# Sharing the low-part split of the normalised token stream between VectorE and GpSimd before the first expert gather

A Trainium2 kernel in raw Bass, reviewed for correctness before it was run.

## The reference

~~~python
import math
import jax, jax.numpy as jnp
from jax import lax
import numpy as np
D_MODEL = 2048
BATCH = 1
SEQ = 256
DEPTH = 1
CHUNK = 64
N_META = 16
LEFT_PAD = CHUNK - N_META
Q_BLOCK = 128
MLA_HEADS = 16
Q_LORA = 512
KV_LORA = 512
QK_NOPE = 128
QK_ROPE = 64
V_HEAD = 128
MLA_WIDTH = MLA_HEADS * V_HEAD
MLA_SCALE = (QK_NOPE + QK_ROPE) ** -0.5
RET_HEADS = 8
RET_DK = 256
RET_DV = 256
RET_WIDTH = RET_HEADS * RET_DV
ROPE_BASE = 10000.0
IN_SIZES = (Q_LORA, KV_LORA, QK_ROPE, RET_HEADS * RET_DK, RET_HEADS * RET_DK, RET_WIDTH, RET_WIDTH, D_MODEL, D_MODEL)
IN_WIDTH = sum(IN_SIZES)
N_GROUPS = 4
EXPERTS_PER_GROUP = 8
N_EXPERTS = N_GROUPS * EXPERTS_PER_GROUP
TOP_K = 2
D_FF_EXPERT = 512
MOE_BLOCK = 128
ALPHA = (2.0 * DEPTH) ** 0.25
BETA = (8.0 * DEPTH) ** -0.25
LN_EPS = 1e-5
kernel_name = 'hybrid_mla_retention_hmoe_deepnorm'
def layer_norm(x, g, b):
    xf = x.astype(jnp.float32)
    mu = jnp.mean(xf, -1, keepdims=True)
    var = jnp.mean(jnp.square(xf - mu), -1, keepdims=True)
    y = (xf - mu) * lax.rsqrt(var + LN_EPS) * g.astype(jnp.float32) + b.astype(jnp.float32)
    return y.astype(x.dtype)
def rms_norm(x, g):
    xf = x.astype(jnp.float32)
    y = xf * lax.rsqrt(jnp.mean(jnp.square(xf), -1, keepdims=True) + LN_EPS) * g.astype(jnp.float32)
    return y.astype(x.dtype)
def rope_tables(pos, dim):
    inv = ROPE_BASE ** (-jnp.arange(0, dim, 2, dtype=jnp.float32) / dim)
    ang = pos.astype(jnp.float32)[:, None] * inv[None, :]
    return jnp.cos(ang), jnp.sin(ang)
def apply_rope(x, cos, sin):
    xf = x.astype(jnp.float32)
    x1, x2 = jnp.split(xf, 2, axis=-1)
    return jnp.concatenate([x1 * cos - x2 * sin, x2 * cos + x1 * sin], axis=-1).astype(x.dtype)
def split_columns(t, sizes):
    outs, start = [], 0
    for s in sizes:
        outs.append(t[..., start:start + s])
        start += s
    return outs
def mla_branch(c_q, c_kv, k_r, w_uq, w_ukv, cq_g, ckv_g, cos, sin, valid, cid):
    bn, lp, _ = c_q.shape
    q = (rms_norm(c_q, cq_g) @ w_uq).reshape(bn, lp, MLA_HEADS, QK_NOPE + QK_ROPE)
    q_nope = q[..., :QK_NOPE]
    q_rope = apply_rope(q[..., QK_NOPE:], cos[:, None, :], sin[:, None, :])
    kv = (rms_norm(c_kv, ckv_g) @ w_ukv).reshape(bn, lp, MLA_HEADS, QK_NOPE + V_HEAD)
    k_nope, v = kv[..., :QK_NOPE], kv[..., QK_NOPE:]
    k_rope = apply_rope(k_r, cos, sin)
    nb = lp // Q_BLOCK
    def to_blocks(t):
        return t.reshape(bn, nb, Q_BLOCK, *t.shape[2:]).swapaxes(0, 1)
    def attend(args):
        qn, qr, qcid = args
        s = (jnp.einsum('bqhd,bkhd->bhqk', qn, k_nope) + jnp.einsum('bqhd,bkd->bhqk', qr, k_rope)).astype(jnp.float32) * MLA_SCALE
        mask = valid[None, :] & (cid[None, :] <= qcid[:, None])
        s = jnp.where(mask[None, None], s, -1e30)
        p = jax.nn.softmax(s, axis=-1).astype(v.dtype)
        return jnp.einsum('bhqk,bkhd->bqhd', p, v)
    o = lax.map(attend, (to_blocks(q_nope), to_blocks(q_rope), cid.reshape(nb, Q_BLOCK)))
    return o.swapaxes(0, 1).reshape(bn, lp, MLA_WIDTH)
def retention_branch(q, k, v, g, gn_g, cos, sin):
    bn, lp, _ = q.shape
    q = apply_rope(q.reshape(bn, lp, RET_HEADS, RET_DK), cos[:, None, :], sin[:, None, :]).astype(jnp.float32)
    k = apply_rope(k.reshape(bn, lp, RET_HEADS, RET_DK), cos[:, None, :], sin[:, None, :]).astype(jnp.float32) * (RET_DK ** -0.5)
    v = v.reshape(bn, lp, RET_HEADS, RET_DV).astype(jnp.float32)
    log_gamma = jnp.log(1.0 - 2.0 ** (-5.0 - jnp.arange(RET_HEADS, dtype=jnp.float32)))
    j = jnp.arange(CHUNK, dtype=jnp.float32)
    diff = j[:, None] - j[None, :]
    intra = jnp.where(diff[None] >= 0, jnp.exp(jnp.maximum(diff, 0.0)[None] * log_gamma[:, None, None]), 0.0)
    xi = jnp.exp((j + 1.0)[:, None] * log_gamma[None, :])
    zeta = jnp.exp((CHUNK - 1.0 - j)[:, None] * log_gamma[None, :])
    gamma_chunk = jnp.exp(CHUNK * log_gamma)
    nc = lp // CHUNK
    def chunks(t):
        return t.reshape(bn, nc, CHUNK, RET_HEADS, t.shape[-1]).swapaxes(0, 1)
    def step(state, inp):
        qc, kc, vc = inp
        s = jnp.einsum('bnhd,bmhd->bhnm', qc, kc) * intra[None]
        o = jnp.einsum('bhnm,bmhe->bnhe', s, vc) + jnp.einsum('bnhd,bhde->bnhe', qc, state) * xi[None, :, :, None]
        state = state * gamma_chunk[None, :, None, None] + jnp.einsum('bmhd,bmhe->bhde', kc * zeta[None, :, :, None], vc)
        return state, o
    state0 = jnp.zeros((bn, RET_HEADS, RET_DK, RET_DV), jnp.float32)
    _, o = lax.scan(step, state0, (chunks(q), chunks(k), chunks(v)))
    o = o.swapaxes(0, 1).reshape(bn, lp, RET_HEADS, RET_DV)
    mu = jnp.mean(o, -1, keepdims=True)
    var = jnp.mean(jnp.square(o - mu), -1, keepdims=True)
    o = ((o - mu) * lax.rsqrt(var + LN_EPS)).reshape(bn, lp, RET_WIDTH) * gn_g.astype(jnp.float32)
    return (jax.nn.silu(g.astype(jnp.float32)) * o).astype(g.dtype)
def mixer_stage(h, w_in, w_uq, w_ukv, cq_g, ckv_g, ret_gn_g, w_pa, w_pb, w_out):
    bn, length, _ = h.shape
    lp = -(-(LEFT_PAD + length) // Q_BLOCK) * Q_BLOCK
    hp = jnp.pad(h, ((0, 0), (LEFT_PAD, lp - LEFT_PAD - length), (0, 0)))
    proj = hp @ w_in
    c_q, c_kv, k_r, rq, rk, rv, rg, ga, gb = split_columns(proj, IN_SIZES)
    idx = jnp.arange(lp)
    cid = idx // CHUNK
    valid = (idx >= LEFT_PAD) & (idx < LEFT_PAD + length)
    pos = idx - LEFT_PAD
    cos_a, sin_a = rope_tables(pos, QK_ROPE)
    cos_b, sin_b = rope_tables(pos, RET_DK)
    o_a = mla_branch(c_q, c_kv, k_r, w_uq, w_ukv, cq_g, ckv_g, cos_a, sin_a, valid, cid)
    o_b = retention_branch(rq, rk, rv, rg, ret_gn_g, cos_b, sin_b)
    sl = slice(LEFT_PAD, LEFT_PAD + length)
    merged = jax.nn.sigmoid(ga[:, sl]) * (o_a[:, sl] @ w_pa) + jax.nn.sigmoid(gb[:, sl]) * (o_b[:, sl] @ w_pb)
    return merged @ w_out
def grouped_expert_ffn(xf, e_id, w1, w3, w2):
    n_tok, d = xf.shape
    n_assign = e_id.shape[0]
    n_blocks = -(-n_assign // MOE_BLOCK) + N_EXPERTS
    cap = n_blocks * MOE_BLOCK
    order = jnp.argsort(e_id)
    e_sorted = e_id[order]
    counts = jnp.bincount(e_id, length=N_EXPERTS)
    starts = jnp.cumsum(counts) - counts
    padded = (counts + MOE_BLOCK - 1) // MOE_BLOCK * MOE_BLOCK
    p_end = jnp.cumsum(padded)
    p_start = p_end - padded
    slot_sorted = (p_start[e_sorted] + jnp.arange(n_assign) - starts[e_sorted]).astype(jnp.int32)
    slot = jnp.zeros((n_assign,), jnp.int32).at[order].set(slot_sorted)
    tok_of_slot = jnp.full((cap,), n_tok, jnp.int32).at[slot].set(jnp.arange(n_assign, dtype=jnp.int32) // TOP_K)
    x_slots = jnp.concatenate([xf, jnp.zeros((1, d), xf.dtype)], axis=0)[tok_of_slot].reshape(n_blocks, MOE_BLOCK, d)
    blk_e = jnp.minimum(jnp.searchsorted(p_end, jnp.arange(n_blocks) * MOE_BLOCK, side='right'), N_EXPERTS - 1)
    def ffn(args):
        xb, e = args
        return (jax.nn.silu(xb @ w1[e]) * (xb @ w3[e])) @ w2[e]
    y = lax.map(ffn, (x_slots, blk_e)).reshape(cap, d)
    return y[slot]
def hier_moe(h, w_group, b_group, w_expert, b_expert, w1, w3, w2):
    bn, length, d = h.shape
    n_tok = bn * length
    xf = h.reshape(n_tok, d)
    tok = jnp.arange(n_tok)
    g_logits = (xf @ w_group).astype(jnp.float32)
    g_sel = jnp.argmax(g_logits + b_group.astype(jnp.float32), axis=-1)
    g_prob = jax.nn.softmax(g_logits, axis=-1)[tok, g_sel]
    e_logits = (xf @ w_expert).astype(jnp.float32).reshape(n_tok, N_GROUPS, EXPERTS_PER_GROUP)[tok, g_sel]
    e_bias = b_expert.astype(jnp.float32).reshape(N_GROUPS, EXPERTS_PER_GROUP)[g_sel]
    _, e_local = lax.top_k(e_logits + e_bias, TOP_K)
    e_w = jax.nn.softmax(jnp.take_along_axis(e_logits, e_local, axis=-1), axis=-1) * g_prob[:, None]
    e_id = (g_sel[:, None] * EXPERTS_PER_GROUP + e_local).reshape(-1).astype(jnp.int32)
    y = grouped_expert_ffn(xf, e_id, w1, w3, w2)
    out = jnp.einsum('nkd,nk->nd', y.reshape(n_tok, TOP_K, d), e_w.astype(y.dtype))
    return out.reshape(bn, length, d)
def setup_inputs(seed: int = 0) -> dict:
    key = jax.random.key(seed)
    ks = jax.random.split(key, 24)
    f32 = jnp.float32
    def nrm(k, shape, scale):
        return jax.random.normal(k, shape, f32) * scale
    return {
        'x': nrm(ks[0], (BATCH, SEQ, D_MODEL), 1.0),
        'meta': nrm(ks[1], (N_META, D_MODEL), 1.0),
        'ln_in_g': 1.0 + nrm(ks[2], (D_MODEL,), 0.02),
        'ln_in_b': nrm(ks[3], (D_MODEL,), 0.02),
        'w_in': nrm(ks[4], (DEPTH, D_MODEL, IN_WIDTH), D_MODEL ** -0.5),
        'w_uq': nrm(ks[5], (DEPTH, Q_LORA, MLA_HEADS * (QK_NOPE + QK_ROPE)), Q_LORA ** -0.5),
        'w_ukv': nrm(ks[6], (DEPTH, KV_LORA, MLA_HEADS * (QK_NOPE + V_HEAD)), KV_LORA ** -0.5),
        'cq_g': 1.0 + nrm(ks[7], (DEPTH, Q_LORA), 0.02),
        'ckv_g': 1.0 + nrm(ks[8], (DEPTH, KV_LORA), 0.02),
        'ret_gn_g': 1.0 + nrm(ks[9], (DEPTH, RET_WIDTH), 0.02),
        'w_pa': nrm(ks[10], (DEPTH, MLA_WIDTH, D_MODEL), BETA * MLA_WIDTH ** -0.5),
        'w_pb': nrm(ks[11], (DEPTH, RET_WIDTH, D_MODEL), BETA * RET_WIDTH ** -0.5),
        'w_out': nrm(ks[12], (DEPTH, D_MODEL, D_MODEL), BETA * D_MODEL ** -0.5),
        'ln1_g': 1.0 + nrm(ks[13], (DEPTH, D_MODEL), 0.02),
        'ln1_b': nrm(ks[14], (DEPTH, D_MODEL), 0.02),
        'w_group': nrm(ks[15], (DEPTH, D_MODEL, N_GROUPS), D_MODEL ** -0.5),
        'b_group': nrm(ks[16], (DEPTH, N_GROUPS), 0.01),
        'w_expert': nrm(ks[17], (DEPTH, D_MODEL, N_EXPERTS), D_MODEL ** -0.5),
        'b_expert': nrm(ks[18], (DEPTH, N_EXPERTS), 0.01),
        'w1': nrm(ks[19], (DEPTH, N_EXPERTS, D_MODEL, D_FF_EXPERT), D_MODEL ** -0.5),
        'w3': nrm(ks[20], (DEPTH, N_EXPERTS, D_MODEL, D_FF_EXPERT), D_MODEL ** -0.5),
        'w2': nrm(ks[21], (DEPTH, N_EXPERTS, D_FF_EXPERT, D_MODEL), BETA * D_FF_EXPERT ** -0.5),
        'ln2_g': 1.0 + nrm(ks[22], (DEPTH, D_MODEL), 0.02),
        'ln2_b': nrm(ks[23], (DEPTH, D_MODEL), 0.02),
    }
def reference(x, meta, ln_in_g, ln_in_b, w_in, w_uq, w_ukv, cq_g, ckv_g, ret_gn_g, w_pa, w_pb, w_out, ln1_g, ln1_b, w_group, b_group, w_expert, b_expert, w1, w3, w2, ln2_g, ln2_b):
    bn = x.shape[0]
    h = jnp.concatenate([jnp.broadcast_to(meta[None].astype(x.dtype), (bn, N_META, D_MODEL)), x], axis=1)
    h = layer_norm(h, ln_in_g, ln_in_b)
    for l in range(DEPTH):
        mix = mixer_stage(h, w_in[l], w_uq[l], w_ukv[l], cq_g[l], ckv_g[l], ret_gn_g[l], w_pa[l], w_pb[l], w_out[l])
        h = layer_norm(ALPHA * h + mix, ln1_g[l], ln1_b[l])
        ffn = hier_moe(h, w_group[l], b_group[l], w_expert[l], b_expert[l], w1[l], w3[l], w2[l])
        h = layer_norm(ALPHA * h + ffn, ln2_g[l], ln2_b[l])
    return h[:, N_META:]
_drawn_inputs = setup_inputs
def setup_inputs(seed=0):
    import zlib
    import numpy as np
    out = dict(_drawn_inputs(seed))
    spreads = {}
    factors = {'w_uq': 2.671,
     'cq_g': 8.0,
     'ckv_g': 8.0,
     'ret_gn_g': 32.166,
     'b_expert': 16.603,
     'ln2_g': 22.495,
     'ln2_b': 22.981,
     'b_group': 40.806}
    for name, (base, spread) in spreads.items():
        noise = np.random.default_rng([zlib.crc32(name.encode()), seed]).standard_normal(out[name].shape)
        drawn = base * np.exp(spread * noise) if base else spread * noise
        out[name] = __import__('jax').numpy.asarray(drawn.astype(out[name].dtype))
    for name, factor in factors.items():
        out[name] = (out[name] * factor).astype(out[name].dtype)
    return out
~~~

## The kernel before

This version passed the check below.

Parts that the change does not touch are left out, as marked.

~~~python
from contextlib import ExitStack
import concourse.bass as bass
from concourse import mybir
F32 = mybir.dt.float32
F32R = mybir.dt.float32r
I32 = mybir.dt.int32
U32 = mybir.dt.uint32
ALU = mybir.AluOpType
ACT = mybir.ActivationFunctionType
AXX = mybir.AxisListType.X
P = 128
D_MODEL = 2048
KD = D_MODEL // P
N_META = 16
SEQ = 256
TT = SEQ // P
LT = N_META + SEQ
X0, X1 = N_META, N_META + P
EPS = 1e-5
ALPHA = 2.0 ** 0.25
H_MLA, NOPE, ROPE, VH = 16, 128, 64, 128
RANK = 512
KR = RANK // P
MLA_SCALE = (NOPE + ROPE) ** -0.5
MLA_PAIRS = H_MLA // 2
H_RET, DK = 8, 256
RET_PAIRS = H_RET // 2
C_CQ, C_CKV, C_KR = 0, 512, 1024
LAT_BANK, SS_BANK, LAT_C0 = (0, 4), (6, 5), (N_META, 0)
C_RQ = C_KR + ROPE
C_RK, C_RV, C_RG = C_RQ + 2048, C_RQ + 4096, C_RQ + 6144
C_GA, C_GB = C_RQ + 8192, C_RQ + 10240
N_GROUPS, PER_GROUP = 4, 8
N_EXP = N_GROUPS * PER_GROUP
FF = 512
KF = FF // P
SLOTS = 64
ROUNDS = SEQ // SLOTS
U = 2048
RING1 = 4
RING2 = 8
HELD = 4
N_CKV = 0
N_CQ = N_CKV + 4
N_KR = N_CQ + 4
N_KV = N_KR + 1
N_Q = N_KV + MLA_PAIRS
N_GA = N_Q + MLA_PAIRS
N_PA = N_GA + 16
N_RET = N_PA + 16
N_GB = N_RET + 16 * RET_PAIRS
N_OUT = N_GB + 32
N_UNITS = N_OUT + 16
# ... lines 54 to 68 left out
def moe_trunk(nc, ins, out):
# ... lines 70 to 78 left out
    def sem(name):
        return ctx.enter_context(nc.semaphore(name))
    with ctx:
# ... lines 82 to 89 left out
        xme = place("xme", [N_META, D_MODEL], 149504)
        mrg = place("mrg", [P, TT, D_MODEL], 165888)
        cqh = place("cqh", [P, KR, LT], 165888, F32R)
        cql = place("cql", [P, KR, LT], 170240, F32R)
# ... lines 94 to 107 left out
        SEEN = [(t, slice(64 * c, 64 * (c + 1)), KT0 * t, KT0 * t + (KT0, KT1)[t] - 64 * (1 - c))
# ... lines 109 to 160 left out
        ps = ctx.enter_context(nc.psum_tensor("ps", [P, 8, 512], F32))
# ... lines 162 to 235 left out
        CONSTS = [(lng[:, :], ins["ln_in_g"]), (lnb[:, :], ins["ln_in_b"]), (ones[:, :], ins["ones"])]
        LATE = [(cg[:, 0, :], ins["cq_g"]), (cg[:, 1, :], ins["ckv_g"]), (rot[:, :], ins["rot"]),
                (cos_a[:, :], ins["cos_a"]), (sin_a[:, :], ins["sin_a"]), (cos_b[:, :], ins["cos_b"]),
                (sin_b[:, :], ins["sin_b"]), (gng[:, :], ins["ret_gn_g"])]
        N_CONST, N_LATE = len(CONSTS), len(LATE)
        XR = (10, 22)
        X_SPLIT = [sum(y not in XR for y in range(x)) for x in range(25)]
        PAIRS = N_EXP // 2
        SCRATCH_ROWS = 2 * SEQ
        OUTSIDE = 4 * SCRATCH_ROWS
        raw2 = place("raw2", [P, RING2, U], 0)
        wl2 = place("wl2", [P, RING2, U], 0, F32R)
        wh2 = place("wh2", [P, HELD, U], 65536, F32R)
        xh1 = place("xh1", [P, TT, KD, P], 98304, F32R)
        xl1 = place("xl1", [P, TT, KD, P], 114688, F32R)
        xg = place("xg", [P, 2, KD, 2, 2 * SLOTS], 131072, F32R)
        yt = place("yt", [P, KD, SEQ], 115712)
# ... lines 253 to 279 left out
        asg = place("asg", [P, TT, N_EXP], M0 + 10304)
        lg = place("lg", [P, TT, N_GROUPS + N_EXP], M0 + 10560)
        r1 = place("r1", [P, TT, N_EXP], M0 + 10848)
        r2 = place("r2", [P, TT, N_EXP], M0 + 11104)
        oh1 = place("oh1", [P, TT, N_EXP], M0 + 11360)
        rs = place("rs", [P, 24], M0 + 11616)
        oh2 = place("oh2", [P, TT, N_EXP], K0 + 4736)
        ohg = place("ohg", [P, TT, N_GROUPS], K0 + 4992)
        eg = place("eg", [P, TT, N_GROUPS], K0 + 5056)
        ex = place("ex", [P, TT, 2], K0 + 5120)
        gmask = place("gmask", [P, TT, N_GROUPS], K0 + 4608)
        slots2 = place("slots2", [P, 2 * SLOTS], K0 + 2560)
        before = place("before", [P, P], K0 + 3072)
        fold = place("fold", [P, SLOTS], K0 + 3584)
        order = place("order", [P, N_EXP], K0 + 3840)
        brt = place("brt", [P, N_GROUPS + N_EXP], K0 + 7616)
        nxf = place("nxf", [1, 4], K0 + 5664)
        nxi = place("nxi", [1, 4], K0 + 5696, I32)
        tokm = place("tokm", [P, TT], K0 + 5152)
        beyond = place("beyond", [P, 1], K0 + 5184)
        dest = place("dest", [P, 2], K0 + 5216, U32)
        wsc = place("wsc", [P, 2], K0 + 5248)
        gscr = nc.dram_tensor("gscr", (2, D_MODEL), F32).ap()
        yscr = nc.dram_tensor("yscr", (SCRATCH_ROWS, D_MODEL), F32).ap()
        s_c2 = sem("s_c2")
        s_tok = sem("s_tok")
        s_h1 = sem("s_h1")
        s_ws = sem("s_ws")
        s_wsp = sem("s_wsp")
        s_wsc = sem("s_wsc")
        s_co = sem("s_co")
        s_yt = sem("s_yt")
        s_ytc = sem("s_ytc")
        s_xh1 = sem("s_xh1")
        s_xl1 = sem("s_xl1")
        s_lg = sem("s_lg")
        s_r1 = sem("s_r1")
        s_r2 = sem("s_r2")
        s_asg = sem("s_asg")
        s_rank = sem("s_rank")
        s_mxr = sem("s_mxr")
        s_mxt = sem("s_mxt")
        s_nx = sem("s_nx")
        s_raw2 = [sem(f"s_raw2_{i}") for i in range(RING2)]
        s_wh2 = sem("s_wh2")
        s_wl2 = sem("s_wl2")
        s_used2 = sem("s_used2")
        s_ac = sem("s_ac")
        s_bc = sem("s_bc")
        s_pd = sem("s_pd")
        s_hm = sem("s_hm")
        s_sg = sem("s_sg")
        s_ha = sem("s_ha")
        s_hb = sem("s_hb")
        s_hp = sem("s_hp")
        s_hxh = sem("s_hxh")
        s_hxl = sem("s_hxl")
        s_pg = sem("s_pg")
        s_gt = sem("s_gt")
        s_xg = sem("s_xg")
        s_yc = sem("s_yc")
        s_yh = sem("s_yh")
        s_ye = [sem(f"s_ye{i}") for i in range(2)]
        s_scat = [sem(f"s_scat{i}") for i in range(2)]
        s_all = sem("s_all")
        s_y = [sem(f"s_y{i}") for i in range(2 * TT)]
        s_ln2 = sem("s_ln2")
        s_fin = sem("s_fin")
        s_next = sem("s_next")
# ... lines 349 to 368 left out
        G_AT = (4, 6, 8, 10, 16, 18, 20, 22)
        FIRST_BANK = (7, 6, 5, 4, 3, 2, 1, 7)
        G_FIRST = (8, 9, 10, 11, 16, 18, 20, 22)
        LAST_BANK = (0, 1, 6, 7)
        def sync_experts(sp):
            def load(turn, x, src):
# ... lines 375 to 380 left out
                else:
                    if n == RING2:
                        sp.wait_ge(s_h1, TT)
                        sp.wait_ge(s_lg, 1)
                        sp.dma_start(ln2g[:, :], ins["ln2_g"].broadcast_to([P, D_MODEL])).then_inc(s_ln2, 16)
                    done(sp, turn, x - RING2)
# ... lines 387 to 423 left out
            sp.dma_start(ln2b[:, :], ins["ln2_b"].broadcast_to([P, D_MODEL])).then_inc(s_ln2b, 16)
            rows_out = out[0].rearrange("(t p) d -> p t d", p=P)
            for i in range(2 * TT):
                sp.wait_ge(s_fin, i + 1)
                t, c = i // 2, slice(D_MODEL // 2 * (i % 2), D_MODEL // 2 * (i % 2 + 1))
                sp.dma_start(rows_out[:, t, c], acc[:, t, c]).then_inc(s_res, 16)
            sp.wait_ge(s_res, 16 * 2 * TT)
        def stage_constants(pool):
            pool.wait_ge(s_m, 9)
            for dst, src in ((ln1g[:, :], ins["ln1_g"].broadcast_to([P, D_MODEL])),
                             (ln1b[:, :], ins["ln1_b"].broadcast_to([P, D_MODEL])),
                             (wr[:, :, 0:N_GROUPS], ins["w_group"][0].rearrange("(k p) n -> p k n", p=P)),
                             (wr[:, :, N_GROUPS:], ins["w_expert"][0].rearrange("(k p) n -> p k n", p=P)),
                             (brt[:, 0:N_GROUPS], ins["b_group"].broadcast_to([P, N_GROUPS])),
                             (brt[:, N_GROUPS:], ins["b_expert"].broadcast_to([P, N_EXP])),
                             (slots2[:, :], ins["slots"]), (before[:, :], ins["before"]),
                             (fold[:, :], ins["fold"]), (order[:, :], ins["order"])):
                pool.dma_start(dst, src).then_inc(s_c2, 16)
            for dst, src in ((g1t, ins["ln1_g"]), (b1t, ins["ln1_b"])):
                pool.dma_start(dst[:, :], src.rearrange("a (k p) -> p (a k)", p=P),
                               allow_slow_non_contiguous=True).then_inc(s_c2, 16)
            nc.gpsimd.iota(tokm[:, :], [[P, TT]], -OUTSIDE, 1,
                           allow_small_or_imprecise_dtypes=True).then_inc(s_tok, 1)
        def pool_experts(pool):
            def scatter(filled, par):
                pool.wait_ge(s_h1, TT)
                pool.wait_ge(s_ye[par], filled)
                pool.indirect_dma_start(yscr[:, :], bass.IndirectOffsetOnAxis(dest[0:SLOTS, par:par + 1], 0),
                                        yall[0:SLOTS, par, :], None, bounds_check=SCRATCH_ROWS - 1,
                                        oob_is_err=False).then_inc(s_scat[par], 16)
            def pairs(first, end):
                with pool.Fori(first, end) as p:
                    scatter(p, 0)
                    scatter(p, 1)
            pairs(1, PAIRS + 1)
            pool.wait_ge(s_nx, 1)
            more = pool.value_load(nxi[0:1, 0:1], min_val=0, max_val=ROUNDS - 1)
            with pool.If(more > 0):
                pairs(PAIRS + 1, PAIRS * (more + 1) + 1)
            for par in range(2):
                pool.wait_ge(s_scat[par], 16 * PAIRS * (more + 1))
            nc.gpsimd.tensor_tensor(marks[:, 5:6], half[:, 0:1], half[:, 0:1], ALU.mult).then_inc(s_all, 1)
        def scalar_experts(act):
            def hi(turn, x):
                if x % 24 in XR:
                    return
                act.wait_ge(s_raw2[slot2(x)], landed2(turn, x))
                if isinstance(turn, int) and 24 * turn + x < HELD:
                    act.wait_ge(s_wused, N_UNITS)
                else:
                    done(act, turn, x - HELD)
                nc.scalar.activation(wh2[:, x % HELD, :], raw2[:, slot2(x), :], ACT.Copy).then_inc(s_wh2, 1)
            def gathered(g, par, q, bank=None):
                act.wait_ge(s_gt, 8 * g + q + 1)
                nc.scalar.activation(xg[:, par, 2 * q:2 * q + 2, :, :],
                                     ps[:, bank or 7 - q % 2, :].rearrange("p (k a c) -> p k a c", k=2, a=2),
                                     ACT.Copy).then_inc(s_xg, 1)
            def copy_up(turn, x, j, v):
                done(act, turn, x)
                need(act, s_hm, j)
                nc.scalar.activation(ab[:, v, :], ps[:, v, :], ACT.Copy).then_inc((s_ac, s_bc)[v], 1)
            def sigmoid(j):
                act.wait_ge(s_hm, j + 1)
                nc.scalar.activation(sg[:, :], ps[:, 6, 0:4 * SLOTS], ACT.Sigmoid).then_inc(s_sg, 1)
            def outputs(turn, x, j, par, before_):
                done(act, turn, x)
                need(act, s_scat[par], 16 * before_)
                nc.scalar.activation(yall[0:SLOTS, par, :].rearrange("p (b c) -> p b c", b=4), ps[0:SLOTS, 2:6, :],
                                     ACT.Copy, scale=wsc[0:SLOTS, par:par + 1]).then_inc(s_yc, 1)
# ... lines 493 to 549 left out
            for t in range(TT):
                act.wait_ge(s_h1, t + 1)
                nc.scalar.activation(xh1[:, t, :, :], mrg[:, t, :].rearrange("q (p k) -> q k p", k=KD),
                                     ACT.Copy).then_inc(s_xh1, 1)
            hi(0, 2)
            hi(0, 3)
            for q in range(8):
                gathered(0, 0, q, FIRST_BANK[q])
            one_round(0, early=weights_exp)
            act.wait_ge(s_nx, 1)
            more = act.value_load(nxi[0:1, 0:1], min_val=0, max_val=ROUNDS - 1)
            with act.If(more > 0):
                with act.Fori(0, more) as r:
                    one_round(PAIRS * (r + 1))
            act.wait_ge(s_acc, 1)
            nc.scalar.activation(yrow[:, 0, 0, :], acc[:, 0, :], ACT.Identity, accum_out=mv[:, 0, 0:1]).then_inc(s_sum, 1)
            act.wait_ge(s_mean, 1)
            nc.scalar.activation(yrow[:, 0, 1, :], acc[:, 0, :], ACT.Square, bias=negmu[:, 0:1],
                                 accum_out=mv[:, 0, 1:2]).then_inc(s_sq2, 1)
        def vector_experts(dve, own):
            for t in range(TT):
                s = nc.vector.bn_aggr(mv[:, t, :], bst[:, t, :, :].rearrange("p a b -> p (a b)"))
            own.after(s)
            nc.vector.tensor_scalar_add(var[:, 0:2], mv[:, 0:2, 1], EPS).then_inc(s_var, 1)
            own.after(nc.vector.tensor_scalar_mul(negmu[:, :], mv[:, 0:2, 0], -1.0))
            dve.wait_ge(s_c2, 16 * 12)
            dve.wait_ge(s_yt, 4)
            for t in range(TT):
                s = nc.vector.scalar_tensor_tensor(mrg[:, t, :], mrg[:, t, :], negmu[:, t:t + 1], ln1g[:, :],
                                                   ALU.add, ALU.mult)
            own.after(s)
            dve.wait_ge(s_rstd, 2 * RET_PAIRS + 4)
            def stream(t):
                nc.vector.scalar_tensor_tensor(mrg[:, t, :], mrg[:, t, :], rstd[:, t:t + 1], ln1b[:, :], ALU.mult,
                                               ALU.add).then_inc(s_h1, 1)
            def stream_rest(t):
                dve.wait_ge(s_xh1, t + 1)
                nc.vector.tensor_tensor(xl1[:, t, :, :], mrg[:, t, :].rearrange("q (p k) -> q k p", k=KD),
                                        xh1[:, t, :, :].bitcast(F32), ALU.subtract).then_inc(s_xl1, 1)
            def lo(turn, x):
                if x % 24 in XR:
                    return
                dve.wait_ge(s_wh2, split_units(turn, x) + 1)
                nc.vector.tensor_tensor(wl2[:, slot2(x), :], raw2[:, slot2(x), :], wh2[:, x % HELD, :].bitcast(F32),
                                        ALU.subtract).then_inc(s_wl2, 1)
            for t in range(TT):
                stream(t)
            def b3(v, n):
                return v.unsqueeze(2).broadcast_to([P, TT, n])
            def first_max(values, n, oh, tmp, top):
                own.after(nc.vector.tensor_reduce(top, values, AXX, ALU.max))
                own.after(nc.vector.tensor_tensor(tmp, values, b3(top, n), ALU.is_ge))
                own.after(nc.vector.scalar_tensor_tensor(tmp, tmp, -64.0, order[:, 0:n].unsqueeze(1).broadcast_to([P, TT, n]),
                                                         ALU.mult, ALU.add))
                own.after(nc.vector.tensor_reduce(top, tmp, AXX, ALU.min))
                own.after(nc.vector.tensor_tensor(oh, tmp, b3(top, n), ALU.is_equal))
            G, E = N_GROUPS, N_EXP
            dve.wait_ge(s_lg, 1)
            for t in range(TT):
                s = nc.vector.scalar_tensor_tensor(lraw[:, t, :], wsumb[:, 0, :], negmu[:, t:t + 1],
                                                   ps[:, t, 0:G + E], ALU.mult, ALU.add)
            own.after(s)
            for t in range(TT):
                s = nc.vector.scalar_tensor_tensor(lg[:, t, :], lraw[:, t, :], rstd[:, t:t + 1], wsumb[:, 1, :],
                                                   ALU.mult, ALU.add)
            own.after(s)
            gl, el = lg[:, :, 0:G], lg[:, :, G:G + E]
            own.after(nc.vector.tensor_tensor(r1[:, :, 0:G], gl, brt[:, 0:G].unsqueeze(1).broadcast_to([P, TT, G]), ALU.add))
            first_max(r1[:, :, 0:G], G, ohg[:, :, :], r2[:, :, 0:G], rs[:, 0:2])
            own.after(nc.vector.tensor_scalar(gmask[:, :, :], ohg[:, :, :], -1.0, 1e30, ALU.add, ALU.mult))
            own.after(nc.vector.tensor_tensor(r1[:, :, :], el, brt[:, G:G + E].unsqueeze(1).broadcast_to([P, TT, E]), ALU.add))
            r14 = r1[:, :, :].rearrange("p t (g e) -> p t g e", g=G)
            own.after(nc.vector.tensor_tensor(r14, r14, gmask[:, :, :].unsqueeze(3).broadcast_to([P, TT, G, PER_GROUP]), ALU.add))
            first_max(r1[:, :, :], E, oh1[:, :, :], r2[:, :, :], rs[:, 8:10])
            own.after(nc.vector.scalar_tensor_tensor(r1[:, :, :], oh1[:, :, :], -4e30, r1[:, :, :], ALU.mult, ALU.add))
            first_max(r1[:, :, :], E, oh2[:, :, :], r2[:, :, :], rs[:, 8:10])
            nc.vector.tensor_tensor(asg[:, :, :], oh1[:, :, :], oh2[:, :, :], ALU.add).then_inc(s_asg, 1)
            dve.wait_ge(s_asg, 1)
            own.after(nc.vector.tensor_scalar(r1[:, :, :], asg[:, :, :], -1000.0, 1000.0, ALU.mult, ALU.add))
            dve.wait_ge(s_rank, 1)
            pr = ps[:, 6:8, 0:E]
            own.after(nc.vector.tensor_tensor(rk_[:, :, 0:E], pr, r1[:, :, :], ALU.add))
            own.after(nc.vector.tensor_scalar_add(rk_[:, :, E:E + 2], rk_[:, :, 0:2], -float(SLOTS)))
            def gather_matrix(g, col):
                need(dve, s_gt, 8 * g)
                slots = slots2[:, :].rearrange("p (a s) -> p a s", a=2).unsqueeze(1).broadcast_to([P, TT, 2, SLOTS])
                ranks = rk_[:, :, bass.ds(col, 2)].unsqueeze(3).broadcast_to([P, TT, 2, SLOTS])
                nc.vector.tensor_tensor(pg[:, :, :].rearrange("p t (a s) -> p t a s", a=2), slots, ranks,
                                        ALU.is_equal).then_inc(s_pg, 1)
            gather_matrix(0, 0)
            own.after(nc.vector.scalar_tensor_tensor(r2[:, :, :], pr, 1.0, asg[:, :, :], ALU.add, ALU.mult))
            nc.vector.tensor_reduce(rs[:, 18:19], r2[:, :, :].rearrange("p t e -> p (t e)"), AXX, ALU.max).then_inc(s_mxr, 1)
            for t in range(TT):
                stream_rest(t)
            for x in range(HELD):
                lo(0, x)
            def exponents():
                own.after(nc.vector.tensor_reduce(rs[:, 2:4], gl, AXX, ALU.max))
                nc.vector.tensor_tensor(eg[:, :, :], gl, b3(rs[:, 2:4], G), ALU.subtract).then_inc(s_r1, 1)
                dve.wait_ge(s_mxr, 1)
                for k, oh in enumerate((oh1, oh2)):
                    own.after(nc.vector.tensor_tensor(r2[:, :, :], oh[:, :, :], el, ALU.mult))
                    own.after(nc.vector.tensor_reduce(rs[:, 10 + 2 * k:12 + 2 * k], r2[:, :, :], AXX, ALU.add))
                own.after(nc.vector.tensor_tensor(rs[:, 14:16], rs[:, 10:12], rs[:, 12:14], ALU.max))
                nc.vector.tensor_tensor(ex[:, :, 0], rs[:, 10:12], rs[:, 14:16], ALU.subtract)
                nc.vector.tensor_tensor(ex[:, :, 1], rs[:, 12:14], rs[:, 14:16], ALU.subtract).then_inc(s_r1, 1)
            def combine_weights():
                dve.wait_ge(s_mxt, 1)
                own.after(nc.vector.tensor_reduce(nxf[:, 0:1], ps[0:1, 5, 0:P], AXX, ALU.max))
                own.after(nc.vector.tensor_scalar(nxf[:, 1:2], nxf[:, 0:1], float(SLOTS), None, ALU.is_gt))
                own.after(nc.vector.scalar_tensor_tensor(nxf[:, 2:3], nxf[:, 0:1], float(2 * SLOTS), nxf[:, 1:2], ALU.is_gt, ALU.add))
                own.after(nc.vector.scalar_tensor_tensor(nxf[:, 3:4], nxf[:, 0:1], float(3 * SLOTS), nxf[:, 2:3], ALU.is_gt, ALU.add))
                nc.vector.tensor_copy(nxi[:, 0:1], nxf[:, 3:4]).then_inc(s_nx, 1)
                dve.wait_ge(s_r2, 2)
                own.after(nc.vector.tensor_reduce(rs[:, 4:6], eg[:, :, :], AXX, ALU.add))
                own.after(nc.vector.tensor_tensor(r2[:, :, 0:G], eg[:, :, :], ohg[:, :, :], ALU.mult))
                own.after(nc.vector.tensor_reduce(rs[:, 6:8], r2[:, :, 0:G], AXX, ALU.add))
                own.after(nc.vector.reciprocal(rs[:, 4:6], rs[:, 4:6]))
                own.after(nc.vector.tensor_tensor(rs[:, 6:8], rs[:, 6:8], rs[:, 4:6], ALU.mult))
                own.after(nc.vector.tensor_tensor(rs[:, 16:18], ex[:, :, 0], ex[:, :, 1], ALU.add))
                own.after(nc.vector.reciprocal(rs[:, 16:18], rs[:, 16:18]))
                own.after(nc.vector.tensor_tensor(rs[:, 16:18], rs[:, 16:18], rs[:, 6:8], ALU.mult))
                own.after(nc.vector.tensor_tensor(ex[:, :, :], ex[:, :, :], b3(rs[:, 16:18], 2), ALU.mult))
                own.after(nc.vector.tensor_tensor(wt[:, :, :], oh1[:, :, :], ex[:, :, 0:1].broadcast_to([P, TT, E]), ALU.mult))
                own.after(nc.vector.tensor_tensor(r2[:, :, :], oh2[:, :, :], ex[:, :, 1:2].broadcast_to([P, TT, E]), ALU.mult))
                own.after(nc.vector.tensor_tensor(wd[:, :, :, 0], wt[:, :, :], r2[:, :, :], ALU.add))
                dve.wait_ge(s_tok, 1)
                own.after(nc.vector.scalar_tensor_tensor(wd[:, :, :, 1], oh2[:, :, :], float(SEQ),
# ... lines 678 to 700 left out
            def hidden_split(j, to=hx):
# ... lines 702 to 704 left out
                nc.vector.tensor_tensor(to[:, :, SLOTS:2 * SLOTS], hv[:, :, :], to[:, :, 0:SLOTS].bitcast(F32),
                                        ALU.subtract).then_inc(s_hxl, 1)
            def last_rest(turn, rounds):
                for c in range(2):
# ... lines 709 to 760 left out
            for t in range(TT):
                s = nc.vector.tensor_tensor(acc[:, t, :].rearrange("q (p k) -> q k p", k=KD), xh1[:, t, :, :].bitcast(F32),
                                            xl1[:, t, :, :].bitcast(F32), ALU.add)
            fin.after(s)
            def collect(t, r):
# ... lines 766 to 803 left out
        def tensor_experts(pe, turn_stream, logits):
# ... lines 805 to 816 left out
            def gather(g, q, *waits):
# ... lines 818 to 822 left out
                for b in range(2):
                    for h, src in enumerate((xh1, xl1)):
                        for t in range(TT):
                            m = nc.tensor.matmul(bank[:, b, :, h, :], src[:, t, 2 * q + b, :],
# ... lines 827 to 829 left out
            def first_gather(q, h, tiles_):
                bank = ps[:, FIRST_BANK[q], :].rearrange("p (k a h s) -> p k a h s", k=2, a=2, h=2)
                for b in range(2):
                    for t in tiles_:
                        m = nc.tensor.matmul(bank[:, b, :, h, :], (xh1, xl1)[h][:, t, 2 * q + b, :],
                                             pg[:, t, :].rearrange("p (a s) -> p a s", a=2),
                                             start=t == 0, stop=t == 1, skip_group_check=True)
# ... lines 837 to 913 left out
                    if k == 0 and not first:
                        mix(turn - 1, j - 1, 1)
                    if k == 12:
                        mix(turn, j, 0, (s_hp, j) if last else (s_xg, 8 * (turn + 1) + 4))
                    if k == 20 and last:
                        mix(turn, j + 1, 1, (s_hp, j + 1))
                    for q in range(8):
                        if k == (G_FIRST if first else G_AT)[q] and not last:
                            gather(turn + 1, q, *([(s_hp, j if q < 2 else j + 1)] if q in (0, 1, 4, 5) else []))
            def one_round(turn, early=False):
                if not early:
                    for q in range(8):
                        gather(turn, q)
                pair(turn, 0, first=True, early=early)
                pair(turn + 1, 1)
                with pe.Fori(1, PAIRS // 2 - 1) as i:
                    pair(turn + 2 * i, 0)
                    pair(turn + 2 * i + 1, 1)
                pair(turn + PAIRS - 2, 0)
                pair(turn + PAIRS - 1, 1, last=True)
                last = turn + PAIRS - 1
                pe.wait_ge(s_hxl, 2 * last + 2)
                pe.wait_ge(s_hp, 2 * last + 2)
                for c in range(KF):
                    down(last, 20 + c, c, LAST_BANK, hx2)
                for par in range(2):
                    pe.wait_ge(s_ye[par], last + 1)
            keep_warm(3)
            pe.wait_ge(s_pg, 1)
            pe.wait_ge(s_mxr, 1)
            pe.wait_ge(s_xh1, TT)
            for q in range(7):
                first_gather(q, 0, (0, 1))
            for t in range(TT):
                pe.wait_ge(s_xl1, t + 1)
                for q in range(7):
                    first_gather(q, 1, (t,))
            pe.wait_ge(s_xg, 1)
            for h in range(2):
                first_gather(7, h, (0, 1))
            one_round(0, early=True)
            more = pe.value_load(nxi[0:1, 0:1], min_val=0, max_val=ROUNDS - 1)
            with pe.If(more > 0):
                with pe.Fori(0, more) as r:
                    one_round(PAIRS * (r + 1))
        block = ctx.enter_context(nc.Block())
        def unit_width(n):
            return 384 if N_Q <= n < N_GA else 512
        def more_loads(n):
            split = {N_KR: 1, **{N_Q + g: 2 for g in range(MLA_PAIRS)}}
            return sum(m for x, m in split.items() if x <= n and x % RING1 == n % RING1)
        @block.sync
        def _(sp):
            def load(n, turn, dst, src):
                need(sp, s_wused, n - RING1 + 1 + 4 * turn if n >= RING1 or not isinstance(turn, int) or turn else 0)
                sp.dma_start(dst, src).then_inc(s_raw[n % RING1], 16)
            def job(n, turn, w, c0):
                for u in range(4):
                    load(n + u, turn, unit_view(raw1, (n + u) % RING1), rows(w, u, c0))
            sp.dma_start(xme[:, :], ins["meta"]).then_inc(s_x[TT], 16)
            for t in range(TT):
                sp.dma_start(xin[:, t, :], ins["x"][0, P * t:P * (t + 1), :]).then_inc(s_x[t], 16)
            for c in range(2):
                sp.dma_start(unit_view(raw1, 0)[:, 2 * c:2 * c + 2, :],
                             rows(w_in, 0, C_CKV)[:, 2 * c:2 * c + 2, :]).then_inc((s_first, s_raw[0])[c], 16)
            for u in range(1, 4):
                load(N_CKV + u, 0, unit_view(raw1, u), rows(w_in, u, C_CKV))
            sp.wait_ge(s_gc0, 1)
            sp.dma_start(gscr.rearrange("a (k p) -> (a k) p", p=P), grow[:, :]).then_inc(s_gst, 16)
# ... lines 983 to 1021 left out
        def _(act):
# ... lines 1023 to 1071 left out
            def sigmoid_a(c):
                act.wait_ge(s_wused, N_GA + 4 * (c + 1))
                b = 2 * (c % 2)
                nc.scalar.activation(mrg[:, :, 512 * c:512 * (c + 1)], ps[:, b:b + 2, :], ACT.Sigmoid).then_inc(s_g, 1)
            act.wait_ge(s_half, 1)
            nc.scalar.activation(marks[:, 6:7], half[:, 0:1], ACT.Identity).then_inc(s_tab, 1)
# ... lines 1078 to 1186 left out
        def _(dve):
            own = Chain(dve, s_dve)
            def lo(n, turn=0):
                dve.wait_ge(s_wh, n + 1 + 4 * turn)
                c = 4 * unit_width(n)
                nc.vector.tensor_tensor(wl[:, n % RING1, 0:c], raw1[:, n % RING1, 0:c],
                                        wh[:, n % RING1, 0:c].bitcast(F32), ALU.subtract).then_inc(s_wl, 1)
            nc.vector.memset(half[:, :], -0.5).then_inc(s_half, 1)
            for c, s in enumerate((s_oa, s_ob, s_g, s_m)):
# ... lines 1196 to 1210 left out
            for c in range(2):
                h = slice(D_MODEL // 2 * c, D_MODEL // 2 * (c + 1))
                nc.vector.tensor_scalar(xin[:, 1, h], xin[:, 1, h], mv[:, 1, 0:1], rstd[:, 1:2], ALU.subtract,
                                        ALU.mult).then_inc(s_xn, 1)
            def split_input(b):
# ... lines 1216 to 1218 left out
                nc.vector.tensor_tensor(htl[:, b, :], ht_tmp[:, b % 4, :], hth[:, b, :].bitcast(F32),
                                        ALU.subtract).then_inc(s_hl, 1)
            for c in range(2):
                if c:
# ... lines 1223 to 1226 left out
                nc.vector.tensor_tensor(wl[:, 0, h], raw1[:, 0, h], wh[:, 0, h].bitcast(F32),
                                        ALU.subtract).then_inc((s_wl0, s_wl)[c], 1)
            for b in range(2, 8):
                split_input(b)
# ... lines 1231 to 1244 left out
            def latent_lo(j, count):
# ... lines 1246 to 1248 left out
                nc.vector.tensor_tensor(l[:, :, c:LT], csq[:, j, :, c:LT], h[:, :, c:LT].bitcast(F32),
                                        ALU.subtract).then_inc(s_cl, 1)
            def rotary_key():
                dve.wait_ge(s_krot, 1)
# ... lines 1253 to 1284 left out
            def store_head(h):
                dve.wait_ge(s_pv, h + 1)
                src = ps[:, 6 + h % 2, 0:SEQ]
                own.after(nc.vector.tensor_scalar_mul(oth[:, h, :], src, 1.0))
                nc.vector.tensor_tensor(otl[:, h, :], src, oth[:, h, :].bitcast(F32), ALU.subtract).then_inc(s_oa, 1)
            def merge_a(c):
                dve.wait_ge(s_wused, N_PA + 4 * (c + 1))
                dve.wait_ge(s_g, c + 2)
                b, dst = 2 * (c % 2), mrg[:, :, 512 * c:512 * (c + 1)]
                nc.vector.tensor_tensor(dst, ps[:, b:b + 2, :], dst, ALU.mult).then_inc(s_m, 1)
            for n in range(N_GA):
# ... lines 1296 to 1343 left out
            def merge_b(turn):
                dve.wait_ge(s_wused, N_GB + 8 * (turn + 1))
                dst = mrg[:, :, bass.ds(512 * turn, 512)]
                own.after(nc.vector.tensor_tensor(gtmp[:, :, :], ps[:, 2:4, :], gate[:, :, :], ALU.mult))
                nc.vector.tensor_tensor(dst, dst, gtmp[:, :, :], ALU.add).then_inc(s_m, 1)
# ... lines 1349 to 1356 left out
            def rope(dst, banks, width, c0, done):
# ... lines 1358 to 1362 left out
                own.after(nc.vector.tensor_tensor(dst[:, :, 0, :], x1, cb, ALU.mult))
                nc.vector.tensor_tensor(dst[:, :, 0, :], dst[:, :, 0, :], ta, ALU.subtract)
                nc.vector.tensor_tensor(tb, x1, sb_, ALU.mult)
                own.after(nc.vector.tensor_tensor(dst[:, :, 1, :], x2, cb, ALU.mult))
# ... lines 1367 to 1388 left out
            def head_norm(g, a):
# ... lines 1390 to 1392 left out
                for t in range(TT):
                    s = nc.vector.tensor_scalar(onat[:, a, t, :], ps[:, 6 + a, DK * t:DK * (t + 1)],
                                                gmv[:, a, t, 0:1], rstd[:, 2 * a + t:2 * a + t + 1],
                                                ALU.subtract, ALU.mult)
                own.after(s)
                nc.vector.tensor_tensor(onat[:, a, :, :], onat[:, a, :, :],
                                        sil[:, :, DK * a:DK * (a + 1)], ALU.mult).then_inc(s_on, 1)
            def store_retained(g, a):
# ... lines 1401 to 1408 left out
                nc.vector.tensor_tensor(otl[:, blk, :], obt[:, :, :], oth[:, blk, :].bitcast(F32),
                                        ALU.subtract).then_inc(s_ob, 1)
            def silu(g):
                dve.wait_ge(s_sig, g + 1)
# ... lines 1413 to 1452 left out
            for b in range(KD):
                dve.wait_ge(s_mth, b + 1)
                nc.vector.tensor_tensor(otl[:, b, :], ps[:, b % 8, 0:SEQ], oth[:, b, :].bitcast(F32),
                                        ALU.subtract).then_inc(s_mtl, 1)
            def residual(j):
                dve.wait_ge(s_rx[j], 48)
# ... lines 1459 to 1468 left out
            def copy_out(j):
                dve.wait_ge(s_wused, N_OUT + 4 * (j + 1))
                c = slice(512 * j, 512 * (j + 1))
                for t in range(TT):
                    nc.vector.scalar_tensor_tensor(mrg[:, t, c], xr[:, t, c], ALPHA, ps[:, 2 * j + t, :], ALU.mult,
                                                   ALU.add).then_inc(s_co, 1)
                for t in range(TT):
                    dve.wait_ge(s_co, 2 * j + t + 1)
                    s = nc.vector.bn_stats(bst[:, t, j, :], mrg[:, t, c])
                own.after(s)
            def router_sums():
                G = N_GROUPS + N_EXP
# ... lines 1481 to 1501 left out
            vector_experts(dve, own)
        @block.gpsimd
        def _(pool):
            pool.dma_start(ident[:, :], ins["ident"]).then_inc(s_ident, 16)
            for dst, src in CONSTS:
                pool.dma_start(dst, src).then_inc(s_const, 16)
            pool.wait_ge(s_half, 1)
            def inverse_roots(count, c0, c1):
                pool.wait_ge(s_var, count)
                nc.gpsimd.tensor_tensor(rstd[:, c0:c1], var[:, c0:c1], half[:, c0:c1], ALU.pow).then_inc(s_rstd, 1)
            def late(c0, c1):
                for dst, src in LATE[c0:c1]:
                    pool.dma_start(dst, src).then_inc(s_late, 16)
            late(0, 2)
            for i, c in enumerate((TT, 0)):
                inverse_roots(i + 1, c, c + 1)
                pool.wait_ge(s_rstd, i + 1)
                nc.gpsimd.tensor_tensor(nmr[:, c:c + 1], negm[:, c:c + 1], rstd[:, c:c + 1], ALU.mult).then_inc(s_nmr, 1)
                late(3 * i + 2, 3 * i + 5)
            inverse_roots(3, 1, 2)
            with pool.Fori(0, RET_PAIRS) as i:
                inverse_roots(2 * i + 4, 0, 2)
                inverse_roots(2 * i + 5, 2, 4)
            stage_constants(pool)
            inverse_roots(2 * RET_PAIRS + 4, 0, 4)
            pool_experts(pool)
            inverse_roots(2 * RET_PAIRS + 5, 0, 2)
        @block.tensor
        def _(pe):
# ... lines 1531 to 1834 left out
            for b in range(KD):
                need(pe, s_mtl, b - 7)
                for t in range(TT):
                    m = nc.tensor.transpose(ps[:, b % 8, P * t:P * (t + 1)], mrg[:, t, P * b:P * (b + 1)],
                                            ident[:, :])
                m.then_inc(s_mt, 1)
            pe.wait_ge(s_mtl, KD)
            def turn_stream(j):
                pe.wait_ge(s_co, 2 * j + 2)
                for t in range(TT):
                    for b in range(4):
                        m = nc.tensor.transpose(ps[:, 2 * j + b // 2, SEQ * (b % 2) + P * t:SEQ * (b % 2) + P * (t + 1)],
                                                mrg[:, t, 512 * j + P * b:512 * j + P * (b + 1)], ident[:, :])
                m.then_inc(s_yt, 1)
            def logits(j):
# ... lines 1850 to 1854 left out
                if j == 3:
                    m.then_inc(s_lg, 1)
            for j in range(4):
                bank = 2 * j
# ... lines 1859 to 1877 left out
_INS = ['x', 'meta', 'ln_in_g', 'ln_in_b', 'w_in', 'w_uq', 'w_ukv', 'cq_g', 'ckv_g', 'ret_gn_g', 'w_pa', 'w_pb',
        'w_out', 'ln1_g', 'ln1_b', 'w_group', 'b_group', 'w_expert', 'b_expert', 'w1', 'w3', 'w2', 'ln2_g', 'ln2_b']
def tables(np):
# ... lines 1881 to 1888 left out
    out["cos_a"], out["sin_a"] = np.tile(c, (4, 1)), np.tile(s, (4, 1))
# ... lines 1890 to 1913 left out
    out["slots"] = np.tile(np.concatenate([slot, slot])[None], (P, 1))
    out["before"] = np.triu(np.ones((P, P), f), 1)
    out["order"] = np.tile(np.arange(N_EXP, dtype=f)[None], (P, 1))
    out["fold"] = np.concatenate([np.eye(SLOTS, dtype=f)] * 2, 0)
    return out
def kernel(**inputs):
# ... lines 1920 to 1929 left out
    for name, a in given.items():
        a = _np.ascontiguousarray(a)
        arrays[f"in_{name}_dram"] = a
        args[name] = nc.dram_tensor(f"in_{name}_dram", a.shape, _mybir.dt.from_np(a.dtype), kind="ExternalInput").ap()
    out = nc.dram_tensor("out_0_dram", (1, SEQ, D_MODEL), F32, kind="ExternalOutput").ap()
# ... lines 1935 to 1938 left out
~~~

## The change

Before the first gather, the normalised stream `mrg` is split into a rounded high part `xh1` and a residual `xl1`, and VectorE used to form both token tiles of the residual. The change gives tile 0 to GpSimd, which is idle there, so that it can run while VectorE works through routing. VectorE keeps only tile 1. The completion semaphore becomes one per tile, so that each tile has a single producer and TensorE can wait for each one separately.

~~~diff
--- before.py
+++ after.py
@@ -310,9 +310,9 @@
         s_co = sem("s_co")
         s_yt = sem("s_yt")
         s_ytc = sem("s_ytc")
         s_xh1 = sem("s_xh1")
-        s_xl1 = sem("s_xl1")
+        s_xl1 = [sem(f"s_xl1_{t}") for t in range(TT)]
         s_lg = sem("s_lg")
         s_r1 = sem("s_r1")
         s_r2 = sem("s_r2")
         s_asg = sem("s_asg")
@@ -454,8 +454,12 @@
             def pairs(first, end):
                 with pool.Fori(first, end) as p:
                     scatter(p, 0)
                     scatter(p, 1)
+            pool.wait_ge(s_lg, 1)
+            pool.wait_ge(s_xh1, 1)
+            nc.gpsimd.tensor_tensor(xl1[:, 0, :, :], mrg[:, 0, :].rearrange("q (p k) -> q k p", k=KD),
+                                    xh1[:, 0, :, :].bitcast(F32), ALU.subtract).then_inc(s_xl1[0], 1)
             pairs(1, PAIRS + 1)
             pool.wait_ge(s_nx, 1)
             more = pool.value_load(nxi[0:1, 0:1], min_val=0, max_val=ROUNDS - 1)
             with pool.If(more > 0):
@@ -584,9 +588,9 @@
                                                ALU.add).then_inc(s_h1, 1)
             def stream_rest(t):
                 dve.wait_ge(s_xh1, t + 1)
                 nc.vector.tensor_tensor(xl1[:, t, :, :], mrg[:, t, :].rearrange("q (p k) -> q k p", k=KD),
-                                        xh1[:, t, :, :].bitcast(F32), ALU.subtract).then_inc(s_xl1, 1)
+                                        xh1[:, t, :, :].bitcast(F32), ALU.subtract).then_inc(s_xl1[t], 1)
             def lo(turn, x):
                 if x % 24 in XR:
                     return
                 dve.wait_ge(s_wh2, split_units(turn, x) + 1)
@@ -638,10 +642,9 @@
                                         ALU.is_equal).then_inc(s_pg, 1)
             gather_matrix(0, 0)
             own.after(nc.vector.scalar_tensor_tensor(r2[:, :, :], pr, 1.0, asg[:, :, :], ALU.add, ALU.mult))
             nc.vector.tensor_reduce(rs[:, 18:19], r2[:, :, :].rearrange("p t e -> p (t e)"), AXX, ALU.max).then_inc(s_mxr, 1)
-            for t in range(TT):
-                stream_rest(t)
+            stream_rest(1)
             for x in range(HELD):
                 lo(0, x)
             def exponents():
                 own.after(nc.vector.tensor_reduce(rs[:, 2:4], gl, AXX, ALU.max))
@@ -944,9 +947,9 @@
             pe.wait_ge(s_xh1, TT)
             for q in range(7):
                 first_gather(q, 0, (0, 1))
             for t in range(TT):
-                pe.wait_ge(s_xl1, t + 1)
+                pe.wait_ge(s_xl1[t], 1)
                 for q in range(7):
                     first_gather(q, 1, (t,))
             pe.wait_ge(s_xg, 1)
             for h in range(2):
~~~

## The check

The check is the build for the chip, then a run in the instruction-level simulator with its race detector on. The run must end, and the outputs must be finite and agree with the reference within bounds. The ways it can end:

A. it passes
B. a data race: two accesses to the same memory (SBUF, PSUM or DRAM) that nothing orders, a PSUM bank conflict among them
C. a semaphore race: a wait that different increments can meet, or an increment or clear that is not ordered with a wait and can change what the wait sees
D. deadlock or hang: instructions wait on each other for ever, whether the build finds the cycle, the simulator stops, or the run times out
E. NaN or inf turns up in an output or on the way
F. wrong values: finite, but they differ from the reference by more than the check allows
G. a read of memory that was never written or still holds another tile's data, or an access out of bounds
H. the build refuses the kernel: no space, an operand or instruction that the hardware rules do not allow, or a check of the builder such as low-precision accumulation
I. the chip stops the program with an error

## The review, before the run

**Order of the new write to `xl1[:, 0]`.** `xl1` starts at 114688 and holds 16384 bytes, so tile 0 is 114688–122880 and tile 1 is 122880–131072. `yt`, at 115712–132096, shares most of that space and is read by the logits matmuls. VectorE was covered by `dve.wait_ge(s_lg, 1)` and, later, `dve.wait_ge(s_rank, 1)`. GpSimd now has its own `pool.wait_ge(s_lg, 1)`. `s_lg` is raised by the last logits matmul (`if j == 3`), so the `yt` reads are over. Earlier users on TensorE precede it in program order.

**Inputs of the GpSimd subtract.** `xh1[:, 0]` comes from ScalarE, whose first `s_xh1` increment belongs to t = 0, so `pool.wait_ge(s_xh1, 1)` is the right count. `mrg[:, 0]` comes from `stream(0)` on VectorE. That order is transitive: ScalarE waits `s_h1` for `t + 1` before it writes `xh1`, and GpSimd waits for ScalarE. `stream(1)` writes only `mrg[:, 1]`.

**Reader on TensorE.** `pe.wait_ge(s_xl1[t], 1)` precedes `first_gather(q, 1, (t,))`. Later gathers follow in program order. Bank 7's second use and the PSUM flags are unchanged.

**Semaphore counts.** `s_xl1[0]` gets one increment from GpSimd and `s_xl1[1]` one from VectorE through `stream_rest(1)`. Each is waited for at 1, and neither producer is in a loop. A single shared semaphore would have let tile 1's increment satisfy tile 0's wait; the split prevents that. Every visible use of `s_xl1` has been converted.

**Later reader on VectorE.** The final `acc` add reads `xl1[:, 0]`, which VectorE no longer writes. By then VectorE has passed `need(dve, s_gt, 8 * g)` for later gathers. Those `s_gt` increments come after TensorE's wait on `s_xl1[0]`, so the order holds.

**Reuse of `mrg` and `xh1`.** GpSimd is a new reader of `mrg[:, 0]`. Expert outputs from ScalarE come after `gathered`, which waits on `s_gt`, so a buffer laid over `mrg` is safe there. `ln2g` waits only on `s_h1` and `s_lg`; it cannot lie in `mrg`, or the old VectorE read would already have raced. Routing results such as `asg`, `lg` and `pg` were already written while `mrg` was live, so they are not there either.

**Progress.** GpSimd reaches the new waits after `inverse_roots(2 * RET_PAIRS + 4, 0, 4)`. The `s_rstd` total is then 2 + 1 + 8 + 1 = 12, which is the count that VectorE needs for `stream`. The `s_c2` transfers and `s_tok` are also issued earlier. Nothing that `s_lg` or `s_xh1` needs comes later on GpSimd, and the first scatter needs expert output anyway. There is no cycle.

**Operands.** All three are SBUF views of 128 partitions by 16 by 128, starting at partition 0. The `mrg` view has a step of 16 elements, which is slow but legal. No PSUM operand is involved. The output is `F32R`, as on VectorE, and the subtraction is the same. A refusal of that output dtype on GpSimd is a small residual risk, since no other visible GpSimd instruction writes it.

**Port and core order.** The Trainium skill's "SBUF — State Buffer" says that VectorE and GpSimd can block one another on the shared pair; that costs time only. The skill's "GPSIMD Engine Reference" warns about one GpSimd instruction reading what other cores wrote in the previous one. No following GpSimd instruction reads `xl1`.

**Least trusted place.** The write now starts after `s_lg` and `s_xh1`, and no longer after `s_rank`. Any scratch inside 114688–122880 used between logits and rank would now race: `lraw`, `wsumb`, or an operand of `keep_warm`. Their placements are not shown. The unexplained gap 114688–115712 is the place to check. The visible small routing buffers sit at `M0` and `K0` offsets, and the `K0` map has free room of 640 bytes at 3968–4608, enough for both 288-byte buffers. A conflict is therefore possible but not indicated.

A 80%, B 9%, C 2%, D 2%, E 1%, F 1%, G 1%, H 3%, I 1%.

Forecast: A.

## The result

The version passed the check. It also gave the right result on a Trainium2 chip.

## An earlier try

An earlier version of this change failed with a data race:

~~~text
RaceCondition: Single-core race (core 0)
WRITE(xl1_125) without proper synchronization with prior op READ(yt_127) which is PE instruction #6328, but this WRITE is only synchronized with PE instructions through #6327.
Prior Instruction I-11371 :  PE Matmult wait:S[s_ytc]>=1 out=[dt.float32@ps_set:[[4096, 128], [1, 36]]] in=[dt.float32@gwr_137_set:[[576, 128], [1, 36]], dt.float32@yt_127_set:[[4096, 128], [1, 128]]] start_tensor_calc=True stop_tensor_calc=False tile_size=(128, 128) tile_position=(0, 0) 
Current Instruction I-6317 :  PL TensorTensor wait:S[s_xh1]>=1 out=[dt.float32r@xl1_125_set:[[4096, 128], [1, 2048]]] in=[dt.float32@mrg_58_set:[[4096, 128], [1, 16], [16, 128]], dt.float32@xh1_124_set:[[4096, 128], [1, 2048]]] op=AluOpType.subtract  update:S[s_xl1_0]++1
~~~

From that version to this one:

~~~diff
--- before.py
+++ after.py
@@ -449,18 +449,19 @@
                 pool.wait_ge(s_h1, TT)
                 pool.wait_ge(s_ye[par], filled)
                 pool.indirect_dma_start(yscr[:, :], bass.IndirectOffsetOnAxis(dest[0:SLOTS, par:par + 1], 0),
                                         yall[0:SLOTS, par, :], None, bounds_check=SCRATCH_ROWS - 1,
                                         oob_is_err=False).then_inc(s_scat[par], 16)
             def pairs(first, end):
                 with pool.Fori(first, end) as p:
                     scatter(p, 0)
                     scatter(p, 1)
+            pool.wait_ge(s_lg, 1)
             pool.wait_ge(s_xh1, 1)
             nc.gpsimd.tensor_tensor(xl1[:, 0, :, :], mrg[:, 0, :].rearrange("q (p k) -> q k p", k=KD),
                                     xh1[:, 0, :, :].bitcast(F32), ALU.subtract).then_inc(s_xl1[0], 1)
             pairs(1, PAIRS + 1)
             pool.wait_ge(s_nx, 1)
             more = pool.value_load(nxi[0:1, 0:1], min_val=0, max_val=ROUNDS - 1)
             with pool.If(more > 0):
                 pairs(PAIRS + 1, PAIRS * (more + 1) + 1)
             for par in range(2):
~~~

## Which parts matter

Each of these was run through the same check:

- the change without its part at lines 458 to 458 (from `pairs(1, PAIRS + 1)`) of the kernel before: deadlocked ("DeadlockException: Deadlock detected! / simulate(): machine quiescent with 60 timeline(s) still parked — deadlock: /   core 0 I-11461: parked on DeviceAcquire { device: Engine { engine: PE, component: WAIT_STAGE }, role: OTHER, parts: DeviceParts { mask: 65535, mode: 0 } }")

## Why

The riskiest place is the GpSimd write to `xl1[:, 0, :, :]`, because `xl1` and `yt` share SBUF. `xl1` lies at 114688–131072, 8192 bytes per token tile, so tile 0 is 114688–122880. `yt` starts at 115712 with 1024 bytes per block. Tile 0 therefore covers `yt` blocks 0 to 6, which TensorE reads for the router logits.

VectorE formed tile 0 only after `dve.wait_ge(s_lg, 1)`, so it was safe by its place in the code. Moving the subtract to another engine loses that order. The earlier try decides this. It waited for `s_xh1` alone, and the detector reported `WRITE(xl1_125)` against `READ(yt_127)` by a matmul that waits for `s_ytc`.

The `s_xh1` chain leads through `s_h1` on VectorE to `dve.wait_ge(s_yt, 4)`. It thus reaches the transposes of the stream but not the logits reads. The one added line, `pool.wait_ge(s_lg, 1)`, closes this: the increment is on the last logits group (`if j == 3`), and the Trainium skill's "TensorE: Matmul & The Clock Gate" says matmuls complete in program order.

The other operands need the second wait. `xh1` tile 0 is raised first by ScalarE's loop over `t`, so `pool.wait_ge(s_xh1, 1)` is the exact count. ScalarE itself waits for `s_h1` at `t + 1`, which also orders `stream(0)`, the writer of `mrg[:, 0, :]`.

The two producers have one semaphore each. GpSimd raises `s_xl1[0]` once, `stream_rest(1)` raises `s_xl1[1]` once, and TensorE waits with `pe.wait_ge(s_xl1[t], 1)`. With a single semaphore, tile 1's increment could have met the wait meant for tile 0 (not run). Leaving `stream_rest(0)` on VectorE would have given tile 0 two unordered writers (not run).

The run without the GpSimd part shows that the part carries weight. On TensorE, in code order, the wait for `s_xl1[0]` comes before the low-part gathers of tile 0, and those before `one_round(0, early=True)`. With the part out, no engine raises `s_xl1[0]`, since VectorE raises only `s_xl1[1]`. No instruction remains that could release this wait, and the run deadlocked; the timeline that the message prints is parked on TensorE's wait stage.

The position on GpSimd matters on both sides. `pairs(1, PAIRS + 1)` begins with scatters that wait for `s_ye`, hence for expert outputs that come after the gathers. A subtract placed behind it would close a cycle (not run). The subtract must also stay behind `inverse_roots(2 * RET_PAIRS + 4, 0, 4)`, whose increment brings `s_rstd` to 2 + 1 + 8 + 1 = 12. VectorE needs that count before `stream`, and so before `s_h1` and `s_xh1`.

The builder accepts the instruction: the earlier try's message shows a GpSimd `TensorTensor` with a `float32r` output.

The evidence does not settle whether the change is faster, nor whether the run took the extra rounds behind `more > 0`. The write may now start before `s_rank`, and the buffers whose `place` lines are left out are cleared only by the pass, not by reading.

## On a chip

The version gave the right result on a Trainium2 chip. The simulator pass leaves timing open: the Trainium skill's "SBUF — State Buffer" says a GpSimd instruction that reads SBUF and a VectorE instruction with two SBUF inputs can block each other, and no run shown measures whether the split saves time. One right run on a chip also does not try every interleaving; freedom from races rests on the waits in the code and on the detector.

## The review in hindsight

The review was right. The step that decided it was working out the byte ranges of `xl1` and `yt`, noting that VectorE had been covered by `dve.wait_ge(s_lg, 1)`, and finding that "GpSimd now has its own `pool.wait_ge(s_lg, 1)`". The earlier try failed at exactly this overlap, so the line the review rested on is the one that mattered.

It also checked the progress side with a count, `s_rstd` at 12, and placed the new wait after the increment that it depends on.

Its least trusted place, scratch inside 114688–122880 used between the logits and the rank step, was a fair open question: the placements of `lraw` and `wsumb` are left out above, and only the pass answers it. The order of the later `acc` add was argued from `need(dve, s_gt, 8 * g)` for gathers whose calls are in omitted lines, so that step was plausible rather than closed by a printed line.

## What to carry to other kernels

When work moves from one engine to another, list every wait that the old engine had already passed before the instruction, not only the waits for its operands. A wait that protects earlier readers of the same bytes under another name must be repeated on the new engine unless something else there, such as another wait, old or newly added, implies the same order; here the `s_xh1` wait did not, and `s_lg` was repeated. Compute the byte ranges of overlaid buffers to find those readers. Where tiles now have different producers, give each its own semaphore, and check that the new producer stands in its queue before anything that depends on the consumer.
